# A change to a kernel

A Trainium2 kernel in Tile for eight cores. Each change is traced through the code before it is run; then its result is given, and at the end why.

## The inputs

From the reference program:

~~~python
D_MODEL = 2048
BATCH = 1
SEQ = 256
DEPTH = 2
HEAD_DIM = 128
ATTN_WIDTH = D_MODEL // 2
N_Q_HEADS = ATTN_WIDTH // HEAD_DIM
N_KV_HEADS = N_Q_HEADS // 4
KV_WIDTH = N_KV_HEADS * HEAD_DIM
CONV_WIDTH = D_MODEL // 4
CONV_KERNEL = 31
SGU_WIDTH = D_MODEL // 4
SGU_HEAD_DIM = 128
SGU_HEADS = SGU_WIDTH // SGU_HEAD_DIM
CHUNK = 128
MIX_WIDTH = ATTN_WIDTH + CONV_WIDTH + SGU_WIDTH
IN_WIDTH = ATTN_WIDTH + 2 * KV_WIDTH + 2 * CONV_WIDTH + 2 * SGU_WIDTH
WINDOW = 128
BLOCK = 128
ROPE_THETA = 500000.0
ROT_DIM = HEAD_DIM // 4
D_FF = ((8 * D_MODEL // 3 + 255) // 256) * 256
EPS = 1e-6
kernel_name = "hybrid_parallel_groups_encoder"
_first_inputs = setup_float32
_narrow_inputs = setup_float32
~~~

The reference program's inputs, by name, type and shape, before any split over the cores:

~~~text
x: bfloat16 [1, 256, 2048]
mix_norm_g: bfloat16 [2, 2048]
w_in: bfloat16 [2, 2048, 3584]
sink: bfloat16 [2, 8]
conv_dw_w: bfloat16 [2, 31, 512]
conv_dw_b: bfloat16 [2, 512]
conv_ln_g: bfloat16 [2, 512]
conv_ln_b: bfloat16 [2, 512]
sgu_ln_g: bfloat16 [2, 512]
sgu_ln_b: bfloat16 [2, 512]
sgu_w: bfloat16 [2, 4, 128, 128]
sgu_b: bfloat16 [2, 4, 128]
w_out: bfloat16 [2, 2048, 2048]
ffn_norm_g: bfloat16 [2, 2048]
w_gate: bfloat16 [2, 2048, 5632]
w_up: bfloat16 [2, 2048, 5632]
w_down: bfloat16 [2, 5632, 2048]
final_norm_g: bfloat16 [2048]
~~~

## The kernel

This version passes the check below. Parts that the changes do not touch are left out, as marked.

~~~python
import numpy as np
import ml_dtypes
import concourse.bass as bass
from concourse import mybir
BF = mybir.dt.bfloat16
F32 = mybir.dt.float32
ACT = mybir.ActivationFunctionType
ALU = mybir.AluOpType
AX = mybir.AxisListType
ENG = mybir.EngineType
GROUPS = [list(range(8))]
EPS = 1e-6
SCALE = 1.0 / float(np.sqrt(128.0))
WINDOW = 3
# ... lines 15 to 34 left out
def _tables():
# ... lines 36 to 41 left out
    qt = np.stack([c2, s2]).transpose(2, 0, 1, 3).reshape(128, 128)
    kt = np.zeros((8, 128, 128), np.float32)
    for r in range(8):
        if r % 4 == 0:
            kt[r] = qt
        else:
            kt[r, :, :64] = 1.0
# ... lines 49 to 51 left out
    m1 = np.where(i[None, :] >= i[:, None], 0.0, -1e30)
    cb = np.concatenate([e2, m1, np.zeros((128, 128)), m0], 1).astype(ml_dtypes.bfloat16)
    return np.eye(128).astype(ml_dtypes.bfloat16), qt, kt.reshape(1024, 128), cb
def kernel(tc, ins, outs):
    nc = tc.nc
# ... lines 57 to 62 stand in the diff
    kt_d = nc.inline_tensor(kt_np, name="tblk")
    cb_d = nc.inline_tensor(cb_np, name="tblb")
    V, A, P, T = nc.vector, nc.scalar, nc.gpsimd, nc.tensor
    with tc.sbuf_pool(name="cst", bufs=1) as cst, tc.sbuf_pool(name="wts", bufs=1) as wp, \
         tc.sbuf_pool(name="act", bufs=1) as ap, tc.sbuf_pool(name="tmp", bufs=1) as tp, \
         tc.psum_pool(name="ps", bufs=8) as pp, \
         tc.manual_schedule(engines={ENG.PE, ENG.Activation, ENG.DVE, ENG.Pool, ENG.SP}):
        def psum(dt=F32):
            if dt == F32:
                return pp.tile([128, 512], F32, tag="ps", name="ps")
            return pp.tile([128, 1024], BF, tag="ps", name="psb")
        hist = []
        def dep(inst, on):
            tc.add_manual_dep(inst.ins, on.ins.name, SYNC, reason="pacing")
        def load(o, i, after=None, window=WINDOW):
            inst = nc.sync.dma_start(out=o, in_=i)
            if window and len(hist) >= window:
                dep(inst, hist[-window])
            if after is not None:
                dep(inst, after)
            hist.append(inst)
            return inst
        def small(o, i):
            return nc.sync.dma_start(out=o, in_=i)
        GA = dict(repeat="R p f -> S p R f")
        A2A = dict(rearrange="R p S f -> S p R f")
        state = {}
        def open_block(stream, bufs, n):
            cm = tc.collective(replica_groups=GROUPS, shared_outs=bufs, sems=n, stream=stream)
            cc = cm.__enter__()
            state.update(cm=cm, cc=cc, i=0)
        def close_block():
            state["cm"].__exit__(None, None, None)
        def send(dst, src, kw=GA):
            cc = state["cc"]
            sem = cc.sems[state["i"]]
            state["i"] += 1
# ... lines 100 to 106 stand in the diff
        yr0 = ap.tile([128, 8, 256], BF, name="yr0")
# ... lines 108 to 114 stand in the diff
        small(g0r[:], ins["mix_norm_g"][0].rearrange("(k p) -> k p", p=128))
        xin = [ap.tile([128, 2048], BF, name=f"xin{b}", tag=f"fo{b}") for b in range(2)]
# ... lines 117 to 137 stand in the diff
        sgw = cst.tile([128, 2, 128], BF, name="sgw")
        snk = cst.tile([128, 2], BF, name="snk")
        gfb = cst.tile([128, 256], BF, name="gfb")
        xown = ap.tile([128, 2, 256], BF, name="xown")
        def bcast(t, nm):
            small(t[:].rearrange("p l e -> p (l e)"), ins[nm].rearrange("l e -> (l e)").partition_broadcast(128))
# ... lines 144 to 167 stand in the diff
        wo = wp.tile([128, 16, 256], BF, name="wo")
        wgu = {(t, c): wp.tile([128, 2, 1408], BF, name=f"wgu{t}{c}") for t in range(2) for c in range(4)}
        wdn = [wp.tile([128, 2048], BF, name=f"wdn{j}") for j in range(6)]
        def load_wo(l, after=None):
            wod = ins["w_out"][l]
            load(wo[0:64, 8:16, :], wod[1024:1536, :].rearrange("(k p) f -> p k f", p=64), after=after)
            load(wo[64:128, 8:16, :], wod[1536:2048, :].rearrange("(k p) f -> p k f", p=64))
            load(wo[:, 0:4, :], wod[0:512, :].rearrange("(k p) f -> p k f", p=128))
            load(wo[:, 4:8, :], wod[512:1024, :].rearrange("(k p) f -> p k f", p=128))
        def load_wgu(l, t, c, after=None):
            gd = ins["w_gate"][l].rearrange("(R t p) f -> p t R f", t=2, p=128)
            ud = ins["w_up"][l].rearrange("(R t p) f -> p t R f", t=2, p=128)
            w, rs = wgu[t, c], slice(2 * c, 2 * c + 2)
            load(w[:, :, 0:704], gd[:, t, rs, :], after=after)
            load(w[:, :, 768:1408], ud[:, t, rs, 0:640])
            load(w[:, :, 704:768], ud[:, t, rs, 640:704])
        def load_wdn(l, j, after=None):
            n = 128 if j < 5 else 64
            load(wdn[j][0:n, :], ins["w_down"][l][128 * j:128 * j + n, :], after=after)
# ... lines 187 to 198 stand in the diff
        P.memset(onesf[:], 1.0)
        mhalf = cst.tile([128, 2], F32, name="mhalf")
        V.memset(mhalf[:], -0.5)
        dum = cst.tile([128, 2], F32, name="dum")
# ... lines 203 to 208 stand in the diff
        act_load(ACT.Gelu)
        def pow_rstd(v, name):
            r = tp.tile([128, 2], F32, name=name)
            P.tensor_tensor(out=r[:], in0=v, in1=mhalf[:], op=ALU.pow)
            return r
        def half_of(r):
            h = tp.tile([128, 2], F32, name="hr")
            V.tensor_scalar(out=h[:], in0=r[:], scalar1=0.5, scalar2=None, op0=ALU.mult)
            return h
        def bc(t, shape, axis=2):
            return t.unsqueeze(axis).to_broadcast(shape)
        ps = psum(BF)
        T.transpose(ps[:, 0:16], g0r[:], identb[0:16, 0:16])
        g0 = cst.tile([128, 16], F32, name="g0")
# ... lines 223 to 251 stand in the diff
            V.tensor_tensor(out=s[:, :, 0:16], in0=src[:, :, 16:32], in1=tab[:, 1, :, 0:16], op=ALU.mult)
            V.tensor_tensor(out=s[:, :, 16:32], in0=src[:, :, 0:16], in1=tab[:, 1, :, 16:32], op=ALU.mult)
# ... lines 254 to 264 stand in the diff
            z = zp["ag"][:, 0:256].rearrange("p (b f) -> p b f", b=2)
            for b in range(2):
                A.activation(out=th[:, b], in_=z[:, b, 64:128], func=ACT.Tanh, scale=r_half[:, b:b + 1])
# ... lines 268 to 282 stand in the diff
                for m in range(16):
# ... lines 284 to 328 stand in the diff
                T.matmul(psc[:, 256 * b:256 * b + 256], lhsT=identb[:], rhs=masks[b], start=(b == 0), stop=False)
            for b in range(2):
                T.matmul(psc[:, 256 * b:256 * b + 256], lhsT=qT[:, 128 * b:128 * b + 128], rhs=kT[:], start=False, stop=(b == 1))
            return psc
        def softmax(l, psc):
            rm = tp.tile([128, 2], F32, name="rm")
            nm = tp.tile([128, 2], F32, name="nm")
# ... lines 336 to 338 left out
            for b in range(2):
                V.tensor_reduce(out=rm[:, b:b + 1], in_=psc[:, 256 * b:256 * b + 256], axis=AX.X, op=ALU.max)
                V.tensor_scalar(out=nm[:, b:b + 1], in0=rm[:, b:b + 1], scalar1=-SCALE, scalar2=nsink[:, l:l + 1], op0=ALU.mult, op1=ALU.min)
                A.activation(out=pe[:, b, :], in_=psc[:, 256 * b:256 * b + 256], func=ACT.Exp, scale=SCALE,
                             bias=nm[:, b:b + 1], accum_out=den[:, b:b + 1])
            A.activation(out=es[:], in_=nm[:], func=ACT.Exp, bias=sinkf[:, l:l + 1])
            return pe, den, es
        def p_norm(pe, den, es):
# ... lines 347 to 350 left out
            ppt = psum(BF)
            for b in range(2):
                V.tensor_scalar(out=pn[:, b, :], in0=pe[:, b, :], scalar1=rd[:, b:b + 1], scalar2=None, op0=ALU.mult)
                for k in range(2):
                    o = 256 * k + 128 * b
                    T.transpose(ppt[:, o:o + 128], pn[:, b, 128 * k:128 * k + 128], identb[:])
            return ppt
        def pv(ppt, vs):
            pts = tp.tile([128, 2, 256], BF, name="pts")
            V.tensor_copy(out=pts[:, 0], in_=ppt[:, 0:256])
            A.copy(out=pts[:, 1], in_=ppt[:, 256:512])
            po = psum()
            for k in range(2):
                T.matmul(po[:, 0:256], lhsT=vs[:, k, :], rhs=pts[:, k, :], start=(k == 0), stop=(k == 1))
# ... lines 365 to 409 stand in the diff
                T.matmul(pxo[t][:, 0:256], lhsT=wo[:, 8 * half + R, 128 * t:128 * t + 128], rhs=mixall[:, half, R, :],
# ... lines 411 to 418 stand in the diff
            c0 = 128 * bs[0]
            for t in range(2):
                A.activation(out=sq[:, t, c0:c0 + n], in_=xr[:, t, c0:c0 + n], func=ACT.Square)
            ps = psum()
            for b in bs:
                for t in range(2):
                    T.matmul(ps[:, b:b + 1], lhsT=sq[:, t, 128 * b:128 * b + 128], rhs=onesb[:, 0:1],
                             start=(b == bs[0] and t == 0), stop=(b == bs[-1] and t == 1))
            part = tp.tile([128, 2], F32, name="part")
            m = len(bs)
            V.tensor_copy(out=part[:, bs[0]:bs[0] + m], in_=ps[:, bs[0]:bs[0] + m])
            dst = allp[i][:] if m == 2 else allp[i][:, :, 0:1]
            send(dst, part[:, bs[0]:bs[0] + m])
        def stat_recv(i, m=2):
            ss = tp.tile([128, 2], F32, name="ss")
            V.tensor_reduce(out=ss[:, 0:m], in_=allp[i][:, :, 0:m].rearrange("p r b -> p b r"), axis=AX.X, op=ALU.add)
# ... lines 435 to 439 left out
        def r_diag(r):
            dg = tp.tile([128, 2, 128], F32, name="dg")
            for b in range(2):
                V.tensor_scalar(out=dg[:, b, :], in0=identf[:], scalar1=r[:, b:b + 1], scalar2=None, op0=ALU.mult)
            return dg
        def r_bcast(dg):
            ps = psum()
            T.matmul(ps[:, 0:256], lhsT=onesf[:], rhs=dg[:].rearrange("p b f -> p (b f)"), start=True, stop=True)
            rb = tp.tile([128, 256], F32, name="rb")
            V.tensor_copy(out=rb[:], in_=ps[:, 0:256])
            return rb
        def scale_g(xr, gcol):
            xg = tp.tile([128, 2, 256], F32, name="xg")
            for t in range(2):
# ... lines 454 to 462 stand in the diff
        T.transpose(ps[:, 0:128], prow[:], identb[:])
# ... lines 464 to 488 stand in the diff
            w = cst.tile([128, 128], BF, name=f"wsT{l}")
# ... lines 490 to 503 stand in the diff
        ps = psum(BF)
        for t in range(2):
# ... lines 506 to 521 stand in the diff
            w_out_mm(pxo, 1, 0)
            w_out_mm(pxo, 1, 1)
# ... lines 524 to 530 stand in the diff
            def gu_mm(t, R, j):
                f, e = (t == 0 and R == 0), (t == 1 and R == 7)
                w = wgu[t, R // 2]
                if j < 5:
                    T.matmul(pgu[j][:, 0:256], lhsT=w[:, R % 2, 128 * j:128 * j + 128], rhs=xall2[:, t, R, :], start=f, stop=False)
                    T.matmul(pgu[j][:, 256:512], lhsT=w[:, R % 2, 768 + 128 * j:896 + 128 * j], rhs=xall2[:, t, R, :], start=False, stop=e)
                else:
                    T.matmul(pgu[j][:, 0:256], lhsT=w[:, R % 2, 640:768], rhs=xall2[:, t, R, :], start=f, stop=e)
            for R in range(8):
                for j in range(6):
                    gu_mm(0, R, j)
# ... lines 542 to 547 stand in the diff
            r2 = stat_recv(0)
# ... lines 549 to 555 stand in the diff
                n = 128 if j < 5 else 64
                hg = tp.tile([128, 256], F32, name="hg", bufs=2)
                V.scalar_tensor_tensor(out=hg[0:n, :], in0=pgu[j][0:n, 0:256], scalar=0.5, in1=r_bc[0:n, :], op0=ALU.mult, op1=ALU.mult)
                tg = tp.tile([128, 256], F32, name="tg", bufs=2)
                A.activation(out=tg[0:n, :], in_=hg[0:n, :], func=ACT.Tanh)
                uu = tp.tile([128, 256], F32, name="uu", bufs=2)
                if j < 5:
                    V.tensor_tensor(out=uu[:], in0=pgu[j][:, 256:512], in1=r_bc[:], op=ALU.mult)
                else:
                    V.tensor_tensor(out=uu[0:64, :], in0=pgu[j][64:128, 0:256], in1=r_bc[64:128, :], op=ALU.mult)
                P.tensor_tensor(out=uu[0:n, :], in0=uu[0:n, :], in1=hg[0:n, :], op=ALU.mult)
                V.scalar_tensor_tensor(out=mid[0:n, j, :], in0=tg[0:n, :], scalar=1.0, in1=uu[0:n, :], op0=ALU.add, op1=ALU.mult)
# ... lines 568 to 576 stand in the diff
            cnt = [0]
            def evac(dst, src):
                cnt[0] += 1
                if cnt[0] % 2:
# ... lines 581 to 599 stand in the diff
                    T.matmul(ps[:, 0:n], lhsT=identb[:], rhs=yr[:, R, :], start=(R == 0), stop=(R == 7))
                return ps
# ... lines 602 to 608 stand in the diff
                p0 = ysum(yr0, 256)
                x_send(p0[:, 0:256], xg[:, 0], 0, xall[:, 0], "xs0")
# ... lines 611 to 620 stand in the diff
                z_mm(zp, 1, "ag", (0,), (0, 1), True, False)
# ... lines 622 to 647 stand in the diff
                    V.tensor_tensor(out=fx[:], in0=pt[:, 0:128], in1=gfb[:, 128 * t:128 * t + 128], op=ALU.mult)
                    send(fall[b][:, t], fx[:])
                def finish(b, i):
                    r = stat_recv(i, 1)
                    fo = ap.tile([128, 8, 2, 128], BF, name=f"fo{b}", tag=f"fo{b}")
                    V.tensor_scalar(out=fo[:, 0:4].rearrange("p r t f -> p t r f"), in0=fall[b][:, :, 0:4], scalar1=r[:, 0:1], scalar2=None, op0=ALU.mult)
                    A.activation(out=fo[:, 4:8].rearrange("p r t f -> p t r f"), in_=fall[b][:, :, 4:8], func=ACT.Copy, scale=r[:, 0:1])
# ... lines 655 to 661 stand in the diff
                send(yr1[0][:], ys1[0][:], A2A)
                for t in range(2):
# ... lines 664 to 676 stand in the diff
~~~

## The check

Each version is built for the chip and then run in the instruction-level simulator with its race detector on. The run must end, and the outputs must be finite and agree with the reference within bounds. A version can fail by a data race, a semaphore race, a deadlock, NaN or inf, wrong values, a read of memory that it has not written, or a refusal by the build. The simulator fills memory that was never written with NaN and refuses most reads of bytes that still belong to an earlier tile. Tile gives a tile its slot at its first write; tiles of one tag take their slots in the order in which the code first writes them, while other ready work may be reordered; a deadlock over slots is found when the kernel is built.

## Change 1, to the kernel above

~~~diff
--- before.py
+++ after.py
@@ -57,6 +57,7 @@
     out = outs[0]
     pid_s = nc.sync.partition_id()
     pid_v = nc.vector.partition_id()
+    pid_p = nc.gpsimd.partition_id()
     id_np, qt_np, kt_np, cb_np = _tables()
     id_d = nc.inline_tensor(id_np, name="tbli")
     qt_d = nc.inline_tensor(qt_np, name="tblq")
@@ -100,7 +101,8 @@
             inc = cc.remote_dma_broadcast_einops(dst, src, remote_sem=sem, **kw)
             cc.wait_inc(sem, inc, acquire=[dst])
         kvall = ap.tile([128, 8, 128], BF, name="kvall")
-        bsa = ap.tile([128, 8, 24], F32, name="bsa")
+        bsc = ap.tile([128, 8, 12], F32, name="bsc")
+        bss = ap.tile([128, 8, 12], F32, name="bss")
         mixall = ap.tile([128, 2, 8, 256], BF, name="mixall")
         xall = ap.tile([128, 2, 8, 256], BF, name="xall")
         xall2 = ap.tile([128, 2, 8, 256], BF, name="xall2")
@@ -108,7 +110,7 @@
         yr1 = [ap.tile([128, 8, 128], BF, name=f"yr1{b}") for b in range(2)]
         allp = [ap.tile([128, 8, 2], F32, name=f"allp{i}") for i in range(3)]
         fall = [xall[:, b].rearrange("p r (t f) -> p t r f", t=2) for b in range(2)]
-        open_block("L0", [kvall[:], bsa[:], mixall[:], xall2[:], allp[0][:]], 7)
+        open_block("L0", [kvall[:], bsc[:], bss[:], mixall[:], xall2[:], allp[0][:]], 8)
         identb = cst.tile([128, 128], BF, name="identb")
         g0r = cst.tile([16, 128], BF, name="g0r")
         small(identb[:], id_d[:, :])
@@ -117,21 +119,20 @@
         xd = ins["x"][0].rearrange("(b p) f -> p b f", p=128)
         for b in range(2):
             load(xin[b][:], xd[:, b, :], window=0)
-        ZG = {"kv": (0, 64), "ag": (64, 192), "us": (192, 320), "q": (320, 448)}
+        ZG = {"kv": (0, 64), "ag": (64, 192), "q": (192, 320), "s": (320, 384), "u": (384, 448)}
         def load_win(l, wz, after=None, hook=None):
             wd = ins["w_in"][l].rearrange("(k p) f -> p k f", p=128)
-            pieces = [(0, 32, 1024), (32, 32, 1280), (64, 64, 1536), (128, 64, 2048), (192, 64, 2560), (256, 64, 3072), (320, 128, 0)]
-            for i, (o, n, src) in enumerate(pieces):
+            pieces = [(0, 32, 1024, 0, 16), (32, 32, 1280, 0, 16), (64, 64, 1536, 0, 16), (128, 64, 2048, 0, 16),
+                      (192, 128, 0, 0, 8), (192, 128, 0, 8, 16), (320, 64, 3072, 0, 16), (384, 64, 2560, 0, 16)]
+            for i, (o, n, src, k0, k1) in enumerate(pieces):
                 if hook:
                     hook(i)
-                load(wz[:, :, o:o + n], wd[:, :, bass.ds(pid_s * n + src, n)], after=after)
+                load(wz[:, k0:k1, o:o + n], wd[:, k0:k1, bass.ds(pid_s * n + src, n)], after=after, window=4)
         qt = cst.tile([128, 2, 2, 32], F32, name="qt")
         kt = cst.tile([128, 2, 2, 32], F32, name="kt")
         cb = cst.tile([128, 448], BF, name="cb")
         prow = cst.tile([128, 128], BF, name="prow")
         cbr = cst.tile([1, 128], BF, name="cbr")
-        clg = cst.tile([128, 2, 64], BF, name="clg")
-        clb = cst.tile([128, 2, 64], BF, name="clb")
         slg = cst.tile([128, 2, 64], BF, name="slg")
         slb = cst.tile([128, 2, 64], BF, name="slb")
         sgb = cst.tile([2, 128], BF, name="sgb")
@@ -144,24 +145,25 @@
         def hook(i):
             if i == 2:
                 small(kt[:].rearrange("p a b f -> p (a b f)"), kt_d[bass.ds(pid_s * 128, 128), :])
+            if i == 4:
                 small(cb[:], cb_d[:, :])
                 for l in range(2):
                     small(prow[32 * l:16 + 32 * l, 0:64], ins["conv_dw_w"][l][0:31:2, :])
                     small(prow[32 * l:15 + 32 * l, 64:128], ins["conv_dw_w"][l][1:31:2, :])
+            if i == 5:
                 small(prow[64:66, :], ins["mix_norm_g"][1][bass.ds(pid_s * 256, 256)].rearrange("(k p) -> k p", p=128))
                 small(prow[66:70, :], ins["ffn_norm_g"].rearrange("l (k p) -> (l k) p", p=128))
-            if i == 4:
+                small(prow[70:72, 0:64], ins["conv_ln_g"][:, :])
+                small(prow[72:74, 0:64], ins["conv_ln_b"][:, :])
                 small(cbr[:], ins["conv_dw_b"].rearrange("l e -> (l e)").unsqueeze(0))
+            if i == 6:
+                small(qt[:].rearrange("p a b f -> p (a b f)"), qt_d[:, :])
                 small(sgw[:], ins["sgu_w"].rearrange("l h p q -> p (l h) q"))
+                small(snk[:], ins["sink"].rearrange("l h -> (l h)").partition_broadcast(128))
+            if i == 7:
                 small(sgb[:], ins["sgu_b"].rearrange("l h p -> (l h) p"))
                 bcast(slb, "sgu_ln_b")
                 bcast(slg, "sgu_ln_g")
-            if i == 5:
-                bcast(clg, "conv_ln_g")
-                bcast(clb, "conv_ln_b")
-            if i == 6:
-                small(qt[:].rearrange("p a b f -> p (a b f)"), qt_d[:, :])
-                small(snk[:], ins["sink"].rearrange("l h -> (l h)").partition_broadcast(128))
         V.memset(prow[:], 0.0)
         wz = [wp.tile([128, 16, 448], BF, name=f"wz{l}") for l in range(2)]
         load_win(0, wz[0], hook=hook)
@@ -187,12 +189,8 @@
         small(xown[:], xd[:, :, bass.ds(pid_s * 256, 256)])
         load_wo(0)
         small(gfb[:], ins["final_norm_g"][:].partition_broadcast(128))
-        for t in range(2):
-            for c in range(4):
-                load_wgu(0, t, c)
-        for j in range(6):
-            load_wdn(0, j)
-        load_win(1, wz[1])
+        for c in range(4):
+            load_wgu(0, 0, c)
         onesb = cst.tile([128, 128], BF, name="onesb")
         V.memset(onesb[:], 1.0)
         onesf = cst.tile([128, 128], F32, name="onesf")
@@ -203,6 +201,9 @@
         V.memset(dum[:], 0.0)
         cpad = cst.tile([128, 288], BF, name="cpad")
         P.memset(cpad[:], 0.0)
+        mid = ap.tile([128, 6, 256], BF, name="mid")
+        P.memset(mid[64:128, 5, :], 0.0)
+        P.memset(wdn[5][64:128, :], 0.0)
         identf = cst.tile([128, 128], F32, name="identf")
         def act_load(f):
             A.activation(out=dum[:, 1:2], in_=dum[:, 0:1], func=f)
@@ -223,29 +224,48 @@
         V.tensor_copy(out=g0[:], in_=ps[:, 0:16])
         s0 = tp.tile([128, 2], F32, name="s0")
         scr = ap.tile([128, 2048], BF, name="scr", tag="ys0")
-        for b in range(2):
-            A.activation(out=scr[:], in_=xin[b][:], func=ACT.Square, accum_out=s0[:, b:b + 1])
-            for q4 in range(4):
-                ps = psum(BF)
+        def warm(n):
+            ps = psum()
+            for i in range(n):
+                T.matmul(ps[:, 0:256], lhsT=onesb[:], rhs=wrm[:], start=(i == 0), stop=(i == n - 1))
+        def xt_group(b, q4, on_act):
+            ps = psum(BF)
+            for k in range(4):
+                kk = 4 * q4 + k
+                T.transpose(ps[:, 128 * k:128 * k + 128], xin[b][:, 128 * kk:128 * kk + 128], identb[:])
+            if on_act:
                 for k in range(4):
                     kk = 4 * q4 + k
-                    T.transpose(ps[:, 128 * k:128 * k + 128], xin[b][:, 128 * kk:128 * kk + 128], identb[:])
+                    A.activation(out=xall[:, kk % 2, kk // 2, 128 * b:128 * b + 128], in_=ps[:, 128 * k:128 * k + 128], func=ACT.Copy, scale=g0[:, kk:kk + 1])
+            else:
                 V.tensor_tensor(out=xall[:, :, 2 * q4:2 * q4 + 2, 128 * b:128 * b + 128].rearrange("p t R f -> p R t f"),
                                 in0=ps[:, 0:512].rearrange("p (R t f) -> p R t f", R=2, t=2),
                                 in1=g0[:, 4 * q4:4 * q4 + 4].rearrange("p (R t) -> p R t", t=2).unsqueeze(3).to_broadcast([128, 2, 2, 128]), op=ALU.mult)
+        wrm = cst.tile([128, 256], BF, name="wrm")
+        V.memset(wrm[:], 0.0)
+        for b in range(2):
+            for q4 in range(4):
+                xt_group(b, q4, q4 == 2 or (b == 1 and q4 == 0))
+        for b in range(2):
+            A.activation(out=scr[:], in_=xin[b][:], func=ACT.Square, accum_out=s0[:, b:b + 1])
         ms0 = tp.tile([128, 2], F32, name="ms")
         V.tensor_scalar(out=ms0[:], in0=s0[:], scalar1=1.0 / 2048, scalar2=EPS, op0=ALU.mult, op1=ALU.add)
         r_tok = pow_rstd(ms0[:], "rx")
         r_half = half_of(r_tok)
         def z_new():
-            return {g: psum() for g in ("kv", "ag", "us", "q")}
-        def z_mm(zp, l, g, ts, bs, first, last):
+            return {g: psum() for g in ("kv", "ag", "q", "su")}
+        def z_mm(zp, l, g, ts, bs, first, last, rs=range(8)):
             lo, hi = ZG[g]
             n = hi - lo
-            seq = [(t, R, b) for t in ts for R in range(8) for b in bs]
+            bank, base, w = (zp["su"], 0 if g == "s" else 64, 128) if g in "su" else (zp[g], 0, n)
+            seq = [(t, R, b) for R in rs for t in ts for b in bs]
             for i, (t, R, b) in enumerate(seq):
-                T.matmul(zp[g][:, b * n:(b + 1) * n], lhsT=xall[:, t, R, 128 * b:128 * b + 128], rhs=wz[l][:, 2 * R + t, lo:hi],
+                T.matmul(bank[:, b * w + base:b * w + base + n], lhsT=xall[:, t, R, 128 * b:128 * b + 128], rhs=wz[l][:, 2 * R + t, lo:hi],
                          start=(first and i == 0), stop=(last and i == len(seq) - 1))
+        def scaled_table(tab, nm):
+            t = tp.tile([128, 2, 2, 32], F32, name=nm)
+            V.tensor_tensor(out=t[:], in0=tab[:], in1=r_tok[:].unsqueeze(1).unsqueeze(3).to_broadcast([128, 2, 2, 32]), op=ALU.mult)
+            return t
         def rope(src, dst, tab, nm):
             a = tp.tile([128, 2, 32], F32, name=nm + "a")
             s = tp.tile([128, 2, 32], F32, name=nm + "s")
@@ -254,11 +274,11 @@
             V.tensor_tensor(out=a[:], in0=src[:, :, 0:32], in1=tab[:, 0], op=ALU.mult)
             V.tensor_tensor(out=dst, in0=a[:], in1=s[:], op=ALU.add)
         def kv_stage(zp):
-            kvf = tp.tile([128, 2, 64], F32, name="kvf")
             kvs = tp.tile([128, 2, 64], BF, name="kvs")
-            V.tensor_tensor(out=kvf[:], in0=zp["kv"][:, 0:128].rearrange("p (b f) -> p b f", b=2), in1=bc(r_tok[:], [128, 2, 64]), op=ALU.mult)
-            A.copy(out=kvs[:, :, 32:64], in_=kvf[:, :, 32:64])
-            rope(kvf, kvs[:, :, 0:32], kt, "k")
+            z = zp["kv"][:, 0:128].rearrange("p (b f) -> p b f", b=2)
+            for b in range(2):
+                A.activation(out=kvs[:, b, 32:64], in_=z[:, b, 32:64], func=ACT.Copy, scale=r_tok[:, b:b + 1])
+            rope(z, kvs[:, :, 0:32], scaled_table(kt, "ktr"), "k")
             send(kvall[:], kvs[:].rearrange("p b f -> p (b f)"))
         def glu_stage(zp):
             th = tp.tile([128, 2, 64], F32, name="th")
@@ -268,15 +288,15 @@
             ar = tp.tile([128, 2, 64], F32, name="ar")
             V.tensor_tensor(out=ar[:], in0=z[:, :, 0:64], in1=bc(r_tok[:], [128, 2, 64]), op=ALU.mult)
             cd = tp.tile([128, 2, 2, 64], BF, name="cd")
-            V.scalar_tensor_tensor(out=cd[:, :, 0], in0=th[:], scalar=1.0, in1=ar[:], op0=ALU.add, op1=ALU.mult)
-            P.tensor_copy(out=cd[:, :, 1], in_=cd[:, :, 0])
+            V.scalar_tensor_tensor(out=cd[:], in0=bc(th[:], [128, 2, 2, 64]), scalar=1.0, in1=bc(ar[:], [128, 2, 2, 64]), op0=ALU.add, op1=ALU.mult)
             return cd
-        def conv_stage(l, cd):
+        def conv_in(cd):
             ps = psum(BF)
             for b in range(2):
                 T.transpose(ps[:, 128 * b:128 * b + 128], cd[:, b].rearrange("p d f -> p (d f)"), identb[:])
             V.tensor_copy(out=cpad[0:64, 15:271], in_=ps[0:64, 0:256])
             A.copy(out=cpad[64:128, 14:270], in_=ps[64:128, 0:256])
+        def conv_taps(l):
             pc = psum()
             for b in range(2):
                 T.matmul(pc[:, 64 * b:64 * b + 64], lhsT=onesb[0:1, :], rhs=cbr[0:1, 64 * l:64 * l + 64], start=(b == 0), stop=False)
@@ -284,45 +304,41 @@
                     T.matmul(pc[:, 64 * b:64 * b + 64], lhsT=cpad[:, 2 * m + 128 * b:2 * m + 128 * b + 128], rhs=dcv[l][:, m, :],
                              start=False, stop=(b == 1 and m == 15))
             return pc
-        def sgu_stage(l, zp):
-            guv = tp.tile([128, 2, 128], F32, name="guv")
-            for b in range(2):
-                A.activation(out=guv[:, b], in_=zp["us"][:, 128 * b:128 * b + 128], func=ACT.Gelu, scale=r_tok[:, b:b + 1])
-            act_load(ACT.Exp)
-            return guv
+        def stat_send(src_of, dst, nm):
+            bst = tp.tile([128, 2, 6], F32, name="bst" + nm)
+            for b in range(2):
+                V.bn_stats(out=bst[:, b], in_=src_of(b))
+            send(dst[:], bst[:].rearrange("p b s -> p (b s)"))
+        def gelu_of(zp, dst, o):
+            for b in range(2):
+                A.activation(out=dst[:, b, o:o + 64], in_=zp["su"][:, 128 * b + o:128 * b + o + 64], func=ACT.Gelu, scale=r_tok[:, b:b + 1])
         def q_stage(zp):
             z = zp["q"][:, 0:256].rearrange("p (b f) -> p b f", b=2)
-            qf = tp.tile([128, 2, 32], F32, name="qf")
             qb = tp.tile([128, 2, 128], BF, name="qb")
-            V.tensor_tensor(out=qf[:], in0=z[:, :, 0:32], in1=bc(r_tok[:], [128, 2, 32]), op=ALU.mult)
-            V.tensor_tensor(out=qb[:, :, 32:128], in0=z[:, :, 32:128], in1=bc(r_tok[:], [128, 2, 96]), op=ALU.mult)
-            rope(qf, qb[:, :, 0:32], qt, "q")
+            for b in range(2):
+                A.activation(out=qb[:, b, 32:128], in_=z[:, b, 32:128], func=ACT.Copy, scale=r_tok[:, b:b + 1])
+            rope(z, qb[:, :, 0:32], qtr, "q")
+            return qb
+        def q_trans(qb):
             ps = psum(BF)
             for b in range(2):
                 T.transpose(ps[:, 128 * b:128 * b + 128], qb[:, b], identb[:])
             qT = tp.tile([128, 256], BF, name="qT")
-            V.tensor_copy(out=qT[:], in_=ps[:, 0:256])
+            A.copy(out=qT[:], in_=ps[:, 0:256])
             return qT
         def k_stage():
-            g4 = (pid_v // 4) * 4
             ks = tp.tile([128, 2, 128], BF, name="ks")
             vs = tp.tile([128, 2, 128], BF, name="vs")
-            kv = kvall[:, bass.ds(g4, 4), :].rearrange("p s (b f) -> p b s f", b=2)
-            V.tensor_copy(out=ks[:].rearrange("p b (s f) -> p b s f", s=4), in_=kv[:, :, :, 0:32])
-            V.tensor_copy(out=vs[:].rearrange("p b (s f) -> p b s f", s=4), in_=kv[:, :, :, 32:64])
+            def kv(pid):
+                return kvall[:, bass.ds((pid // 4) * 4, 4), :].rearrange("p s (b f) -> p b s f", b=2)
+            V.tensor_copy(out=ks[:].rearrange("p b (s f) -> p b s f", s=4), in_=kv(pid_v)[:, :, :, 0:32])
+            P.tensor_copy(out=vs[:].rearrange("p b (s f) -> p b s f", s=4), in_=kv(pid_p)[:, :, :, 32:64])
             ps = psum(BF)
             for b in range(2):
                 T.transpose(ps[:, 128 * b:128 * b + 128], ks[:, b], identb[:])
             kT = tp.tile([128, 256], BF, name="kT")
-            A.copy(out=kT[:], in_=ps[:, 0:256])
+            V.tensor_copy(out=kT[:], in_=ps[:, 0:256])
             return kT, vs
-        def stats_stage(pc, guv):
-            bst = tp.tile([128, 2, 2, 6], F32, name="bst")
-            for b in range(2):
-                V.bn_stats(out=bst[:, 1, b], in_=guv[:, b, 64:128])
-            for b in range(2):
-                V.bn_stats(out=bst[:, 0, b], in_=pc[:, 64 * b:64 * b + 64])
-            send(bsa[:], bst[:].rearrange("p k b s -> p (k b s)"))
         def scores(qT, kT):
             psc = psum()
             for b in range(2):
@@ -365,45 +381,41 @@
             mat = tp.tile([128, 256], BF, name="mat")
             V.tensor_copy(out=mat[:], in_=po[:, 0:256])
             send(mixall[:, 0], mat[:])
-        def ln_stage(l, pc, guv):
-            mv = tp.tile([128, 4, 2], F32, name="mv")
-            for k in range(2):
-                for b in range(2):
-                    V.bn_aggr(out=mv[:, 2 * k + b, :], in_=bsa[:, :, 12 * k + 6 * b:12 * k + 6 * b + 6])
-            ve = tp.tile([128, 4], F32, name="ve")
+        def ln_stat(stats, nm):
+            mv = tp.tile([128, 2, 2], F32, name="mv" + nm)
+            for b in range(2):
+                V.bn_aggr(out=mv[:, b, :], in_=stats[:, :, 6 * b:6 * b + 6])
+            ve = tp.tile([128, 2], F32, name="ve" + nm)
             V.tensor_scalar(out=ve[:], in0=mv[:, :, 1], scalar1=1.0, scalar2=EPS, op0=ALU.mult, op1=ALU.add)
-            rs_s = pow_rstd(ve[:, 2:4], "rss")
-            rs_c = pow_rstd(ve[:, 0:2], "rsc")
-            cn = tp.tile([128, 2, 64], F32, name="cn")
-            for b in range(2):
-                V.scalar_tensor_tensor(out=cn[:, b], in0=pc[:, 64 * b:64 * b + 64], scalar=mv[:, b, 0:1], in1=clgh[:, l], op0=ALU.subtract, op1=ALU.mult)
-            vn = tp.tile([128, 2, 64], BF, name="vn")
-            for b in range(2):
-                V.tensor_scalar(out=vn[:, b], in0=guv[:, b, 64:128], scalar1=mv[:, 2 + b, 0:1], scalar2=rs_s[:, b:b + 1], op0=ALU.subtract, op1=ALU.mult)
-            for b in range(2):
-                V.scalar_tensor_tensor(out=cn[:, b], in0=cn[:, b], scalar=rs_c[:, b:b + 1], in1=clbh[:, l], op0=ALU.mult, op1=ALU.add)
-            ct = tp.tile([128, 2, 64], F32, name="ct")
-            A.activation(out=ct[:], in_=cn[:], func=ACT.Tanh)
-            psp = psum()
-            T.matmul(psp[:, 0:128], lhsT=wsT[l][:], rhs=vn[:].rearrange("p b e -> p (b e)"), start=True, stop=True)
-            return cn, ct, psp
+            return mv, pow_rstd(ve[:], "rs" + nm)
+        def ln_apply(dst, src_of, mv, rs):
+            for b in range(2):
+                V.tensor_scalar(out=dst[:, b], in0=src_of(b), scalar1=mv[:, b, 0:1], scalar2=rs[:, b:b + 1], op0=ALU.subtract, op1=ALU.mult)
         def u_pre(l, guv):
             ug = tp.tile([128, 2, 64], F32, name="ug")
             uc = tp.tile([128, 2, 64], F32, name="uc")
-            P.tensor_tensor(out=ug[:], in0=guv[:, :, 0:64], in1=bc(slg[:, l], [128, 2, 64], 1), op=ALU.mult)
-            P.tensor_tensor(out=uc[:], in0=guv[:, :, 0:64], in1=bc(csg[:, l], [128, 2, 64], 1), op=ALU.mult)
+            P.tensor_tensor(out=ug[:], in0=guv[:, :, 64:128], in1=bc(slg[:, l], [128, 2, 64], 1), op=ALU.mult)
+            P.tensor_tensor(out=uc[:], in0=guv[:, :, 64:128], in1=bc(csg[:, l], [128, 2, 64], 1), op=ALU.mult)
             return ug, uc
-        def mc_stage(cn, ct, psp, ug, uc):
-            mct = tp.tile([128, 2, 128], BF, name="mct")
+        def sgu_mm(l, vn):
+            psp = psum()
+            T.matmul(psp[:, 0:128], lhsT=wsT[l][:], rhs=vn[:].rearrange("p b e -> p (b e)"), start=True, stop=True)
+            return psp
+        def sgu_out(mct, psp, ug, uc):
             st = tp.tile([128, 2, 64], F32, name="st")
             V.tensor_tensor(out=st[:], in0=psp[:, 0:128].rearrange("p (b e) -> p b e", b=2), in1=ug[:], op=ALU.mult)
-            V.tensor_tensor(out=mct[:, :, 64:128], in0=st[:], in1=uc[:], op=ALU.add)
-            V.scalar_tensor_tensor(out=mct[:, :, 0:64], in0=ct[:], scalar=1.0, in1=cn[:], op0=ALU.add, op1=ALU.mult)
+            P.tensor_tensor(out=mct[:, :, 64:128], in0=st[:], in1=uc[:], op=ALU.add)
+        def mc_stage(l, mct):
             ps = psum(BF)
             for b in range(2):
                 T.transpose(ps[:, 128 * b:128 * b + 128], mct[:, b, :], identb[:])
             mcs = tp.tile([128, 256], BF, name="mcs")
-            A.copy(out=mcs[:], in_=ps[:, 0:256])
+            ht = tp.tile([64, 256], F32, name="ht")
+            hh = tp.tile([64, 256], F32, name="hh")
+            A.activation(out=ht[:], in_=ps[0:64, 0:256], func=ACT.Tanh, scale=pTh[0:64, l:l + 1], bias=pTh[0:64, 2 + l:3 + l])
+            V.tensor_scalar(out=hh[:], in0=ps[0:64, 0:256], scalar1=pTh[0:64, l:l + 1], scalar2=pTh[0:64, 2 + l:3 + l], op0=ALU.mult, op1=ALU.add)
+            A.copy(out=mcs[64:128, :], in_=ps[64:128, 0:256])
+            V.scalar_tensor_tensor(out=mcs[0:64, :], in0=ht[:], scalar=1.0, in1=hh[:], op0=ALU.add, op1=ALU.mult)
             send(mixall[:, 1], mcs[:])
         def w_out_mm(pxo, half, t):
             for R in range(8):
@@ -411,8 +423,9 @@
                          start=(half == 1 and R == 0), stop=(half == 0 and R == 7))
         def x_send(ps, xg, gcol, dst, nm):
             xs = tp.tile([128, ps.shape[-1]], BF, name=nm)
-            V.scalar_tensor_tensor(out=xs[:], in0=ps, scalar=pT[:, gcol:gcol + 1], in1=xg, op0=ALU.mult, op1=ALU.add)
+            inst = V.scalar_tensor_tensor(out=xs[:], in0=ps, scalar=pT[:, gcol:gcol + 1], in1=xg, op0=ALU.mult, op1=ALU.add)
             send(dst, xs[:])
+            return inst
         def sumsq(xr, i, bs=(0, 1)):
             sq = tp.tile([128, 2, 256], BF, name="sq")
             n = 128 * len(bs)
@@ -454,9 +467,12 @@
                 P.tensor_scalar(out=xg[:, t], in0=xr[:, t], scalar1=pT[:, gcol + t:gcol + t + 1], scalar2=None, op0=ALU.mult)
             return xg
         zp = z_new()
+        warm(6)
         z_mm(zp, 0, "kv", (0, 1), (0, 1), True, True)
+        qtr = None
+        warm(20)
+        z_mm(zp, 0, "ag", (0, 1), (0, 1), True, True)
         kv_stage(zp)
-        z_mm(zp, 0, "ag", (0, 1), (0, 1), True, True)
         cd = glu_stage(zp)
         masks = [cb[:, 192:448], cb[:, 64:320]]
         ps = psum(BF)
@@ -464,25 +480,40 @@
         pT_ = cst.tile([128, 128], F32, name="pT")
         V.tensor_copy(out=pT_[:], in_=ps[:, 0:128])
         pT = pT_[:, 64:70]
+        pTh = cst.tile([128, 4], F32, name="pTh")
+        V.tensor_scalar(out=pTh[:], in0=pT_[:, 70:74], scalar1=0.5, scalar2=None, op0=ALU.mult)
         dcv = []
         for l in range(2):
             d = cst.tile([128, 16, 64], BF, name=f"dcv{l}")
-            V.tensor_tensor(out=d[:], in0=cb[:, 0:64].unsqueeze(1).to_broadcast([128, 16, 64]),
-                            in1=pT_[:, 32 * l:16 + 32 * l].unsqueeze(2).to_broadcast([128, 16, 64]), op=ALU.mult)
+            (V if l == 0 else P).tensor_tensor(out=d[:], in0=cb[:, 0:64].unsqueeze(1).to_broadcast([128, 16, 64]),
+                                               in1=pT_[:, 32 * l:16 + 32 * l].unsqueeze(2).to_broadcast([128, 16, 64]), op=ALU.mult)
             dcv.append(d)
-            if l == 0:
-                pc = conv_stage(0, cd)
-        z_mm(zp, 0, "us", (0, 1), (0, 1), True, True)
-        guv = sgu_stage(0, zp)
-        stats_stage(pc, guv)
+        conv_in(cd)
+        z_mm(zp, 0, "q", (0, 1), (0, 1), True, False, range(0, 4))
+        pc = conv_taps(0)
+        stat_send(lambda b: pc[:, 64 * b:64 * b + 64], bsc, "c")
+        z_mm(zp, 0, "q", (0, 1), (0, 1), False, True, range(4, 8))
+        qtr = scaled_table(qt, "qtr")
+        qb = q_stage(zp)
+        kT, vs = k_stage()
+        qT = q_trans(qb)
+        psc = scores(qT, kT)
         wsT = []
         csg = cst.tile([128, 2, 64], F32, name="csg")
         rsw = cst.tile([128, 2], F32, name="rsw")
-        V.tensor_reduce(out=rsw[:], in_=sgw[:], axis=AX.X, op=ALU.add)
+        sinkf = cst.tile([128, 2], F32, name="sinkf")
+        V.tensor_copy(out=sinkf[:], in_=snk[:])
+        nsink = cst.tile([128, 2], F32, name="nsink")
+        V.tensor_scalar(out=nsink[:], in0=snk[:], scalar1=-1.0, scalar2=None, op0=ALU.mult)
+        guv = tp.tile([128, 2, 128], F32, name="guv")
+        z_mm(zp, 0, "s", (0, 1), (0, 1), True, False)
+        gelu_of(zp, guv, 0)
+        stat_send(lambda b: guv[:, b, 0:64], bss, "s")
         ps = psum(BF)
         T.transpose(ps[:, 256:258], sgb[:], identb[0:2, 0:2])
         for l in range(2):
             T.transpose(ps[:, 128 * l:128 * l + 128], sgw[:, l, :], identb[:])
+        V.tensor_reduce(out=rsw[:], in_=sgw[:], axis=AX.X, op=ALU.add)
         sgbT = cst.tile([128, 2], F32, name="sgbT")
         V.tensor_copy(out=sgbT[:], in_=ps[:, 256:258])
         for l in range(2):
@@ -490,14 +521,9 @@
             V.tensor_copy(out=w[:], in_=ps[:, 128 * l:128 * l + 128])
             wsT.append(w)
             V.tensor_scalar(out=csg[:, l], in0=slb[:, l], scalar1=rsw[:, l:l + 1], scalar2=sgbT[:, l:l + 1], op0=ALU.mult, op1=ALU.add)
-        clgh = cst.tile([128, 2, 64], F32, name="clgh")
-        V.tensor_scalar(out=clgh[:], in0=clg[:], scalar1=0.5, scalar2=None, op0=ALU.mult)
-        clbh = cst.tile([128, 2, 64], F32, name="clbh")
-        V.tensor_scalar(out=clbh[:], in0=clb[:], scalar1=0.5, scalar2=None, op0=ALU.mult)
-        sinkf = cst.tile([128, 2], F32, name="sinkf")
-        V.tensor_copy(out=sinkf[:], in_=snk[:])
-        nsink = cst.tile([128, 2], F32, name="nsink")
-        V.tensor_scalar(out=nsink[:], in0=snk[:], scalar1=-1.0, scalar2=None, op0=ALU.mult)
+        z_mm(zp, 0, "u", (0, 1), (0, 1), False, True)
+        gelu_of(zp, guv, 64)
+        act_load(ACT.Exp)
         P.tensor_copy(out=identf[:], in_=identb[:])
         xres = ap.tile([128, 2, 256], F32, name="xres")
         xres2 = ap.tile([128, 2, 256], F32, name="xres2")
@@ -506,16 +532,21 @@
             for b in range(2):
                 T.transpose(ps[:, 256 * t + 128 * b:256 * t + 128 * b + 128], xown[:, b, 128 * t:128 * t + 128], identb[:])
         V.tensor_copy(out=xres[:].rearrange("p t f -> p (t f)"), in_=ps[:, 0:512])
-        z_mm(zp, 0, "q", (0, 1), (0, 1), True, True)
         for l in range(2):
-            kT, vs = k_stage()
-            qT = q_stage(zp)
+            if l == 1:
+                psc = scores(qT, kT)
             ug, uc = u_pre(l, guv)
-            psc = scores(qT, kT)
-            cn, ct, psp = ln_stage(l, pc, guv)
+            mct = tp.tile([128, 2, 128], BF, name="mct")
+            vn = tp.tile([128, 2, 64], BF, name="vn")
+            mvc, rsc = ln_stat(bsc, "c")
+            mvs, rss = ln_stat(bss, "s")
             pe, den, es = softmax(l, psc)
-            mc_stage(cn, ct, psp, ug, uc)
+            ln_apply(mct[:, :, 0:64], lambda b: pc[:, 64 * b:64 * b + 64], mvc, rsc)
+            ln_apply(vn, lambda b: guv[:, b, 0:64], mvs, rss)
+            psp = sgu_mm(l, vn)
+            sgu_out(mct, psp, ug, uc)
             ppt = p_norm(pe, den, es)
+            mc_stage(l, mct)
             pv(ppt, vs)
             xg = scale_g(xres, 2 + 2 * l)
             pxo = [psum(), psum()]
@@ -524,7 +555,11 @@
             w_out_mm(pxo, 0, 0)
             x_send(pxo[0][:, 0:256], xg[:, 0], 2 + 2 * l, xall2[:, 0], "xs0")
             w_out_mm(pxo, 0, 1)
-            x_send(pxo[1][:, 0:256], xg[:, 1], 3 + 2 * l, xall2[:, 1], "xs1")
+            gate = x_send(pxo[1][:, 0:256], xg[:, 1], 3 + 2 * l, xall2[:, 1], "xs1")
+            for c in range(4):
+                load_wgu(l, 1, c, after=gate)
+            for j in range(6):
+                load_wdn(l, j)
             for t in range(2):
                 V.tensor_tensor(out=xres2[:, t, :], in0=pxo[t][:, 0:256], in1=xres[:, t, :], op=ALU.add)
             pgu = [psum() for _ in range(6)]
@@ -542,6 +577,7 @@
                 if R == 1:
                     sumsq(xres2, 0)
             if l == 0:
+                load_win(1, wz[1])
                 for c in range(4):
                     load_wgu(1, 0, c)
                 load_wo(1)
@@ -549,7 +585,6 @@
             dg = r_diag(r2)
             r_bc = r_bcast(dg)
             xg = scale_g(xres2, 0) if l == 0 else None
-            mid = ap.tile([128, 6, 256], BF, name="mid")
             for j in (0, 1, 2, 5, 3, 4):
                 for R in range(8):
                     gu_mm(1, R, j)
@@ -568,9 +603,7 @@
             close_block()
             if l == 0:
                 act_load(ACT.Gelu)
-                for c in range(4):
-                    load_wgu(1, 1, c)
-                open_block("L1", [yr0[:], yr1[0][:], yr1[1][:], xall[:], allp[1][:], kvall[:], bsa[:], mixall[:], xall2[:], allp[0][:]], 14)
+                open_block("L1", [yr0[:], yr1[0][:], yr1[1][:], xall[:], allp[1][:], kvall[:], bsc[:], bss[:], mixall[:], xall2[:], allp[0][:]], 15)
             else:
                 open_block("L2", [yr0[:], yr1[0][:], yr1[1][:], xall[:], allp[1][:], allp[2][:]], 9)
             JO = (0, 1, 2, 5, 3, 4)
@@ -581,19 +614,21 @@
                     A.copy(out=dst, in_=src)
                 else:
                     V.tensor_copy(out=dst, in_=src)
-            def down(t, c0, n, ys):
+            def down(t, c0, n, ys, lead=1):
                 per = 512 // n
-                for g in range(8 // per):
-                    ps = psum()
-                    k = 0
+                groups = list(range(8 // per))
+                while groups:
+                    gs, groups = groups[:lead], groups[lead:]
+                    lead = 1
+                    pss = [psum() for _ in gs]
                     for j in JO:
-                        for h in range(per):
-                            m = 128 if j < 5 else 64
-                            o = 256 * (g * per + h) + 128 * t
-                            T.matmul(ps[:, n * h:n * h + n], lhsT=wdn[j][0:m, o:o + 128], rhs=mid[0:m, j, c0:c0 + n],
-                                     start=(k == 0), stop=(k == 6 * per - 1))
-                            k += 1
-                    evac(ys[:, g * per:(g + 1) * per, :], ps[:].rearrange("p (a f) -> p a f", a=per))
+                        for g, ps in zip(gs, pss):
+                            for h in range(per):
+                                o = 256 * (g * per + h) + 128 * t
+                                T.matmul(ps[:, n * h:n * h + n], lhsT=wdn[j][:, o:o + 128], rhs=mid[:, j, c0:c0 + n],
+                                         start=(j == JO[0] and h == 0), stop=(j == JO[-1] and h == per - 1))
+                    for g, ps in zip(gs, pss):
+                        evac(ys[:, g * per:(g + 1) * per, :], ps[:].rearrange("p (a f) -> p a f", a=per))
             def ysum(yr, n):
                 ps = psum()
                 for R in range(8):
@@ -602,7 +637,7 @@
             ys0 = ap.tile([128, 8, 256], BF, name="ys0", tag="ys0")
             ys1 = [ap.tile([128, 8, 128], BF, name=f"ys1{b}") for b in range(2)]
             if l == 0:
-                down(0, 0, 256, ys0)
+                down(0, 0, 256, ys0, lead=2)
                 send(yr0[:], ys0[:], A2A)
                 down(1, 0, 128, ys1[0])
                 send(yr1[0][:], ys1[0][:], A2A)
@@ -611,10 +646,8 @@
                 V.tensor_tensor(out=xres[:, 0], in0=p0[:, 0:256], in1=xres2[:, 0], op=ALU.add)
                 down(1, 128, 128, ys1[1])
                 send(yr1[1][:], ys1[1][:], A2A)
-                for j in range(6):
-                    load_wdn(1, j)
+                p1 = ysum(yr1[0], 128)
                 zp = z_new()
-                p1 = ysum(yr1[0], 128)
                 x_send(p1[:, 0:128], xg[:, 1, 0:128], 1, xall[:, 1, :, 0:128], "xs1")
                 V.tensor_tensor(out=xres[:, 1, 0:128], in0=p1[:, 0:128], in1=xres2[:, 1, 0:128], op=ALU.add)
                 z_mm(zp, 1, "kv", (0,), (0, 1), True, False)
@@ -622,26 +655,38 @@
                 p1 = ysum(yr1[1], 128)
                 x_send(p1[:, 0:128], xg[:, 1, 128:256], 1, xall[:, 1, :, 128:256], "xs2")
                 V.tensor_tensor(out=xres[:, 1, 128:256], in0=p1[:, 0:128], in1=xres2[:, 1, 128:256], op=ALU.add)
-                z_mm(zp, 1, "us", (0,), (0, 1), True, False)
+                z_mm(zp, 1, "q", (0,), (0, 1), True, False)
                 sumsq(xres, 1)
-                z_mm(zp, 1, "q", (0,), (0, 1), True, False)
-                z_mm(zp, 1, "kv", (1,), (0,), False, False)
-                z_mm(zp, 1, "ag", (1,), (0,), False, False)
-                z_mm(zp, 1, "us", (1,), (0,), False, False)
+                z_mm(zp, 1, "s", (0,), (0, 1), True, False)
+                z_mm(zp, 1, "u", (0,), (0, 1), False, False)
+                for g in ("kv", "ag", "q", "s", "u"):
+                    z_mm(zp, 1, g, (1,), (0,), False, False)
                 z_mm(zp, 1, "kv", (1,), (1,), False, True)
                 r_tok = stat_recv(1)
                 r_half = half_of(r_tok)
                 kv_stage(zp)
                 z_mm(zp, 1, "ag", (1,), (1,), False, True)
                 cd = glu_stage(zp)
-                z_mm(zp, 1, "us", (1,), (1,), False, True)
-                guv = sgu_stage(1, zp)
-                z_mm(zp, 1, "q", (1,), (0, 1), False, True)
-                pc = conv_stage(1, cd)
-                stats_stage(pc, guv)
+                z_mm(zp, 1, "q", (1,), (1,), False, True)
+                qtr = scaled_table(qt, "qtr")
+                qb = q_stage(zp)
+                z_mm(zp, 1, "s", (1,), (1,), False, False)
+                z_mm(zp, 1, "u", (1,), (1,), False, True)
+                guv = tp.tile([128, 2, 128], F32, name="guv")
+                conv_in(cd)
+                gelu_of(zp, guv, 0)
+                qT = q_trans(qb)
+                pc = conv_taps(1)
+                stat_send(lambda b: guv[:, b, 0:64], bss, "s")
+                kT, vs = k_stage()
+                gelu_of(zp, guv, 64)
+                act_load(ACT.Exp)
+                stat_send(lambda b: pc[:, 64 * b:64 * b + 64], bsc, "c")
             else:
                 def final_x(ps, t, b):
-                    V.tensor_tensor(out=xres[:, t, 128 * b:128 * b + 128], in0=ps[:, 0:128], in1=xres2[:, t, 128 * b:128 * b + 128], op=ALU.add)
+                    c = slice(128 * b, 128 * b + 128)
+                    V.tensor_tensor(out=xres[:, t, c], in0=ps[:, 0:128], in1=xres2[:, t, c], op=ALU.add)
+                def final_send(t, b):
                     pt = psum()
                     T.transpose(pt[:, 0:128], xres[:, t, 128 * b:128 * b + 128], identf[:])
                     fx = tp.tile([128, 128], BF, name="fx", bufs=2)
@@ -655,7 +700,7 @@
                     od = out[0][128 * b:128 * b + 128, :]
                     nc.sync.dma_start(out=od[:, 0:1024], in_=fo[:, 0:4].rearrange("p r t f -> p (r t f)"))
                     nc.sync.dma_start(out=od[:, 1024:2048], in_=fo[:, 4:8].rearrange("p r t f -> p (r t f)"))
-                down(0, 0, 128, ys0[:, :, 0:128])
+                down(0, 0, 128, ys0[:, :, 0:128], lead=2)
                 down(1, 0, 128, ys0[:, :, 128:256])
                 send(yr0[:], ys0[:], A2A)
                 down(0, 128, 128, ys1[0])
@@ -664,13 +709,17 @@
                     p = ysum(yr0[:, :, 128 * t:128 * t + 128], 128)
                     final_x(p, t, 0)
                 sumsq(xres, 1, (0,))
+                final_send(0, 0)
+                final_send(1, 0)
                 down(1, 128, 128, ys1[1])
                 send(yr1[1][:], ys1[1][:], A2A)
                 p = ysum(yr1[0], 128)
                 final_x(p, 0, 1)
+                final_send(0, 1)
                 finish(0, 1)
                 p = ysum(yr1[1], 128)
                 final_x(p, 1, 1)
                 sumsq(xres, 2, (1,))
+                final_send(1, 1)
                 finish(1, 2)
                 close_block()
~~~

### Trace

1. Hunks in order.
 - `pid_p` is added on Pool.
 - `bsa` splits into `bsc` and `bss`, and L0 asks for 8 semaphores.
 - `ZG` and `load_win` get eight pieces, `window=4` and moved hooks; rows 70 to 73 of `prow` are new; `clg` and `clb` go.
 - Early loads shrink to `load_wgu(0, 0, c)`.
 - `mid` and `wdn[5]` get early memsets.
 - `xt_group`, `warm`, `wrm` and `z_mm` with the shared bank `su` are new.
 - `kv_stage`, `glu_stage`, the conv split, `stat_send`, `gelu_of`, `q_stage` and `k_stage` are rewritten.
 - `ln_stat`, `ln_apply`, `sgu_mm`, `sgu_out` and `mc_stage` replace the old norm code.
 - `x_send` returns its instruction; the layer 0 order changes; `gate` paces loads.
 - L1 asks for 15 semaphores; `down` gets `lead`; layer 1 and the final sends are reordered.

2. Semaphore counts. L0 sends are kv 1, `bsc` 1, `bss` 1, mixall 2, xall2 2, `allp[0]` 1, total 8. L1 sends are yr0, two of yr1, xall 3 (`xs0`, `xs1`, `xs2`), `allp[1]` 1, kv 1, stats 2, mixall 2, xall2 2, `allp[0]` 1, total 15. L2 sends are three yr, four `fall`, two `allp`, total 9. Each send takes its own `cc.sems[i]`, and all cores trace the same order. The counts agree.

3. `z_mm` on `su`. Is `g in "su"` true for a wrong name? "kv", "ag" and "q" are not substrings; "s" and "u" are. With w = 128, s writes columns 0:64 and 128:192; u writes 64:128 and 192:256. In layer 0 the first s matmul has `start=True`, which by the Trainium skill's PSUM page clears the bits of the whole bank on the written quadrants. The first u matmul has start False, finds its columns clear and overwrites. The ACT read of s happens while the group is unstopped; the same page says that hardware allows a synchronised read of a partial sum mid-group, and Tile orders same-bank accesses. In layer 1, s starts the bank, u follows with False, then (t=1, b=0) and (t=1, b=1) complete every t and b, with the stop on u. Correct sums.

4. The q group in layer 0: R 0 to 3 with start, R 4 to 7 with stop; `conv_taps` between them owns another tile. R 0 to 3 reads k = 2R+t = 0..7, which is the `(192, 128, 0, 0, 8)` piece; the rest is the next piece. In layer 1, q gets t=0 both b, t=1 b=0, t=1 b=1. Complete.

5. PSUM slots, eight. In layer 0, kv and ag die in their stages. At `psc`, pc and psc live; su makes three, the `sgw` transposes four, the xown tile three after su ends. In the loop psp, ppt, the `mc_stage` tile, po and two pxo follow as psc and pc are released. Then six pgu plus the `sumsq` tile make seven. Both pxo were last read by `xres2` before pgu's first write. In layer 1, kv, ag, q and su plus the `sumsq` tile make five. `down` with lead 2 holds two. No tile needs a slot whose last reader is traced later.

6. `down` over 128 rows. For j = 5 it reads `wdn[5][64:128]` and `mid[64:128, 5]`. Both are zeroed by Pool before `load_wdn(0, 5)` writes rows 0:64, and `mid[0:n, j, :]` with n = 64 leaves the zeros. `mid` is now one tile for both layers. Start: j = 2D-first entry of `JO` and h = 0, one bank per group; stop: j = 4 and the last h. With n = 128, two groups under lead 2; with n = 256, four groups as 2, 1, 1. No NaN enters.

7. Loads. Does SP wait on something behind it? `gate` is the DVE op of `xs1`, traced before the loads. `load_wgu(0, 1, c)` precedes `gu_mm(1, ...)`; `load_wdn(0, j)` precedes `down`. `load_win(1)` and `load_wgu(1, 0, c)` come after the `gu_mm(0, ...)` loop in the code, so write-after-read edges point backwards. In layer 1, `wgu[1, c]` and `wdn` were last read in layer 0. No cycle, and every reader has its writer earlier.

8. Parameters. `prow` rows 70:72 and 72:74 are free of 0:16, 32:48 and 64:70, and the memset precedes the hook. `pTh` columns 0, 1 are half of g and 2, 3 half of b, channels on partitions 0:64. `mc_stage` forms (1 + tanh(y/2)) * y/2, the old formula, on transposed data. ACT and DVE read one `ps` bank, and Tile orders them. `kt`, `cb`, `qt`, `snk`, `slg`, `slb`, `cbr` and `sgb` are all loaded in hooks traced before use; `sinkf`, `nsink` and `masks` precede `softmax` and `scores`.

9. Layouts. guv now has s in 0:64 and u in 64:128; `u_pre` reads 64:128, the statistics and `ln_apply` 0:64. `bst` flattens to 12 per core, and `ln_stat` reads 6b:6b+6 over eight cores. Scaling the rope tables by `r_tok` commutes with the rotation; `qtr` is remade in layer 1 after `r_tok` is new. `xt_group` on ACT writes `kk % 2, kk // 2`, the same place as DVE's R and t.

10. Operands. Pool's `vs` copy, `sgu_out` add and `dcv[1]` use SBUF only, with `pid_p` on its own engine. `kvall` is acquired by the send, and the kv send precedes `k_stage`. DVE ops have at most one PSUM tensor. PSUM writes by matmul and transpose only.

11. `cd` in `glu_stage` is one scalar_tensor_tensor whose inputs are `[128, 2, 2, 64]` with a zero step in the third dim, three free dims that do not merge. The passing tensor_tensor in the x transposes also had three. The Trainium skill notes a 3-D layout without immediates for tensor_tensor, and does not say what scalar_tensor_tensor takes. The values are right: each b holds the row twice, as the removed Pool copy made. This stays an open risk of a refusal, not a finding.

12. Reuse in the tail. `fall` aliases xall, a shared output of L2 opened after L1 closed. `final_send(0,0)` and `(1,0)` follow their `final_x`, and `finish(0, 1)` follows both sends; `fx` has two slots. The rope tile "ks" and `k_stage`'s share a name, but each is read before the next write. In SBUF, `ht`, `hh`, the scaled tables and `wrm` are about offset by `cn`, `ct`, `kvf`, `qf`, `clg`, `clb`, `clgh` and `clbh`.

13. Forecast: no race, cycle, unwritten read or wrong sum follows. The riskiest new access is u accumulating in the bank that s opened, closed by `start=(first and i == 0)` with first False. The remaining doubt is the build's limit in step 11. A pass is the more likely result.

Verdict before the run: it passes the check (chance of passing: 69 in 100).

### Result

The version was refused by the build.

~~~text
AssertionError: scalar_tensor_tensor: in0 lowers to [[128, 128], [64, 2], [0, 2], [1, 64]], which has 3 free dimensions of more than one element; the compiler back end takes at most two besides the partition dimension (contiguous dimensions merge: slice or rearrange the operand so that they do, or issue one scalar_tensor_tensor per outer index) (the compiler back end: "ScalarTensorTensor instruction requires 2D or 3D inputs")
~~~

## Trying a fix

Step 11 named this operand as an open risk; the message confirms it. In `glu_stage`, `in0=bc(th[:], [128, 2, 2, 64])` lowers to free dims `[64, 2], [0, 2], [1, 64]`, three against a limit of two. One instruction per `b` drops the outermost dim; other printed `scalar_tensor_tensor` calls have at most two.

~~~diff
--- before.py
+++ after.py
@@ -289,5 +289,6 @@
             V.tensor_tensor(out=ar[:], in0=z[:, :, 0:64], in1=bc(r_tok[:], [128, 2, 64]), op=ALU.mult)
             cd = tp.tile([128, 2, 2, 64], BF, name="cd")
-            V.scalar_tensor_tensor(out=cd[:], in0=bc(th[:], [128, 2, 2, 64]), scalar=1.0, in1=bc(ar[:], [128, 2, 2, 64]), op0=ALU.add, op1=ALU.mult)
+            for b in range(2):
+                V.scalar_tensor_tensor(out=cd[:, b], in0=bc(th[:, b], [128, 2, 64], 1), scalar=1.0, in1=bc(ar[:, b], [128, 2, 64], 1), op0=ALU.add, op1=ALU.mult)
             return cd
         def conv_in(cd):
~~~

For each `b` the inputs lower to a zero step of count 2 and a unit step of count 64, two free dims; the output `cd[:, b]` is contiguous. Both halves of the duplicate are still written before the transposes, with the same values. No tile or semaphore is added. The refusal came before any simulation, so a race or wrong value elsewhere in this large change could still show, but the traced counts, bank use and load order give none. Chance of passing: 80 in 100.

The patched version stopped with an error in the simulator.

~~~text
concourse.bass_interp.WorkerFailure: Worker process crashed during simulation: 2 (exit code 1), 3 (exit code 1), 4 (exit code 1), 5 (exit code 1), 6 (exit code 1), 7 (exit code 1), 8 (exit code 1)
Worker 2 raised RuntimeError: Attempt to read from psum tensor ps_304 but that data is in the middle of an accumulation group.
(The other workers' errors are in this exception's `raised`, and on stderr.)
~~~

### A second try, on top of the first

The first fault is gone: the build accepted the split, and a fault that it hid now shows. The message, with the other workers' errors not printed, refuses a read of `ps_304` inside an open accumulation group. The likely tile is layer 0's `zp["su"]`: `z_mm(zp, 0, "s", (0, 1), (0, 1), True, False)` opens the bank without a stop, `gelu_of(zp, guv, 0)` reads it, and only the later u call stops. Every other printed group stops before its reader, and layer 1 reads after u's stop. Step 3 argued from the hardware, which permits such a read; the simulator does not. The repair must close s before the read and give u its own group. By the Trainium skill's PSUM page a start clears bits, not data.

~~~diff
--- before.py
+++ after.py
@@ -508,5 +508,5 @@
         V.tensor_scalar(out=nsink[:], in0=snk[:], scalar1=-1.0, scalar2=None, op0=ALU.mult)
         guv = tp.tile([128, 2, 128], F32, name="guv")
-        z_mm(zp, 0, "s", (0, 1), (0, 1), True, False)
+        z_mm(zp, 0, "s", (0, 1), (0, 1), True, True)
         gelu_of(zp, guv, 0)
         stat_send(lambda b: guv[:, b, 0:64], bss, "s")
@@ -523,5 +523,5 @@
             wsT.append(w)
             V.tensor_scalar(out=csg[:, l], in0=slb[:, l], scalar1=rsw[:, l:l + 1], scalar2=sgbT[:, l:l + 1], op0=ALU.mult, op1=ALU.add)
-        z_mm(zp, 0, "u", (0, 1), (0, 1), False, True)
+        z_mm(zp, 0, "u", (0, 1), (0, 1), True, True)
         gelu_of(zp, guv, 64)
         act_load(ACT.Exp)
~~~

The s group now stops before `gelu_of(zp, guv, 0)`, and u opens and closes a group of its own after that read, to which Tile orders its writes. The s sums are complete, so clearing their bits costs nothing; u's columns for both `b` start clear and overwrite. No tile, slot or semaphore changes. The tile number is not tied to a line by the message, and a later fault may still be hidden, which is the remaining risk. Chance of passing: 83 in 100.

The patched version passed the check.

The pass confirms that closing s before `gelu_of(zp, guv, 0)` removes the simulator's refusal, and that the split operand is right; the patched version was not run on a chip. The second patch quiets the check rather than mending a fault of the hardware: the chip allows a synchronised read in mid-group, a stop has no observable effect there, and the added start on u leaves the values as they were. It keeps the shared `su` bank and the early Gelu, giving up only the joint s and u group of layer 0. The try's "must" is too strong: reading s only after u's stop, as layer 1 does, would also keep the read out of an open group, at the cost of the early Gelu. No run tested either `z_mm` edit alone.

## Why change 1 failed

The deciding rule comes from the build's own message: a scalar_tensor_tensor operand may keep at most two free dims besides the partition. Neighbouring dims of more than one element merge only when the outer step equals the inner step times the inner count, and a zero step between two others prevents it. `ar` was broadcast in the same way as `th`. Before the change, `[128, 2, 64]` operands and a separate Pool copy kept `glu_stage` within the limit.

The second rule is the simulator's: a PSUM read must not take data that is in the middle of an open accumulation group. Before the change, "us" was one group in a bank of its own, stopped before its Gelu. A start on u afterwards is safe because s is already complete: a start clears written-bits over the bank and leaves data in place.

On a chip. The build refuses this version, so no program exists and nothing reaches a chip.

The trace in hindsight. Step 11 reached the right line, then left it as "an open risk of a refusal, not a finding". It leaned on the passing `V.tensor_tensor` in the x transposes, which also has three free dims. That is a different instruction, and its acceptance says nothing about scalar_tensor_tensor.

The printed code did give a hint: every other scalar_tensor_tensor printed, in the passing code and in the change, has at most two free dims, and the old `glu_stage` paid for a separate Pool copy to make the duplicate. The forecast should have weighed that more heavily.

Step 3 saw that s is read while its group is unstopped and accepted it on what hardware allows. The check runs in the simulator, which refused such a read once the build had let the version through. The patched version passed with the group closed first, so the first message had hidden a second fault.

To carry over. For any scalar_tensor_tensor, above all one that folds two instructions into one by a broadcast, write out each operand's [step, count] list, merge what is contiguous, and check that at most two free dims remain; a tensor_tensor that takes three is no evidence. For any matmul group, above all where two are folded into one bank, check also that no read of its data falls between its start and its stop, since the simulator refuses a read in mid-group that hardware allows.
